# A change to a kernel

A Trainium2 kernel in Tile for eight cores. Each change is traced through the code before it is run; then its result is given, and at the end why.

## The inputs

From the reference program:

~~~python
D_MODEL = 1024
BATCH = 1
SEQ = 512
DEPTH = 1
MEM_LEN = 256
EPS = 1e-6
CONV_K = 4
GDN_HEADS = 8
GDN_DK = 128
GDN_DV = 128
GDN_DIM = GDN_HEADS * GDN_DV
GDN_CHUNK = 64
GDN_COLS = 4 * GDN_DIM + 2 * GDN_HEADS
SSM_DIM = D_MODEL
SSM_HEADDIM = 64
SSM_HEADS = SSM_DIM // SSM_HEADDIM
SSM_GROUPS = 2
SSM_HPG = SSM_HEADS // SSM_GROUPS
SSM_STATE = 128
SSM_CHUNK = 128
SSM_BC = SSM_GROUPS * SSM_STATE
SSM_COLS = 2 * SSM_DIM + 2 * SSM_BC + SSM_HEADS
MIX_DIM = GDN_DIM + SSM_DIM
IN_COLS = GDN_COLS + SSM_COLS
MEM_HEADS = 4
MEM_HEADDIM = D_MODEL // MEM_HEADS
D_FF = 4 * D_MODEL
kernel_name = "hybrid_gdn_ssd_parallel_heads_memxattn"
_drawn_inputs = setup_float32
def setup_float32(seed: int = 0) -> dict:
    key = jax.random.key(0)
    ks = jax.random.split(key, 26)
    nrm = lambda k, shape, s: jax.random.normal(k, shape, jnp.float32) * s
    gain = lambda k, n: 1.0 + 0.02 * jax.random.normal(k, (n,), jnp.float32)
    return {
        "x": nrm(ks[0], (BATCH, SEQ, D_MODEL), 1.0),
        "mem": nrm(ks[1], (BATCH, MEM_LEN, D_MODEL), 1.0),
        "norm1_w": gain(ks[2], D_MODEL),
        "w_in": nrm(ks[3], (D_MODEL, IN_COLS), D_MODEL ** -0.5),
        "gdn_conv_w": nrm(ks[4], (CONV_K, 3 * GDN_DIM), CONV_K ** -0.5),
        "gdn_a_log": jnp.log(jax.random.uniform(ks[5], (GDN_HEADS,), minval=1.0, maxval=16.0)),
        "gdn_dt_bias": _inv_softplus_dt(ks[6], GDN_HEADS),
        "gdn_norm_w": gain(ks[7], GDN_DV),
        "ssm_conv_w": nrm(ks[8], (CONV_K, SSM_DIM + 2 * SSM_BC), CONV_K ** -0.5),
        "ssm_conv_b": nrm(ks[9], (SSM_DIM + 2 * SSM_BC,), 0.02),
        "ssm_a_log": jnp.log(jax.random.uniform(ks[10], (SSM_HEADS,), minval=1.0, maxval=16.0)),
        "ssm_dt_bias": _inv_softplus_dt(ks[11], SSM_HEADS),
        "ssm_d": gain(ks[12], SSM_HEADS),
        "ssm_norm_w": gain(ks[13], SSM_DIM),
        "w_out": nrm(ks[14], (MIX_DIM, D_MODEL), MIX_DIM ** -0.5),
        "norm2_w": gain(ks[15], D_MODEL),
        "mem_norm_w": gain(ks[16], D_MODEL),
        "wq_mem": nrm(ks[17], (D_MODEL, D_MODEL), D_MODEL ** -0.5),
        "wk_mem": nrm(ks[18], (D_MODEL, D_MODEL), D_MODEL ** -0.5),
        "wv_mem": nrm(ks[19], (D_MODEL, D_MODEL), D_MODEL ** -0.5),
        "wo_mem": nrm(ks[20], (D_MODEL, D_MODEL), D_MODEL ** -0.5),
        "norm3_w": gain(ks[21], D_MODEL),
        "w_up": nrm(ks[22], (D_MODEL, D_FF), D_MODEL ** -0.5),
        "w_down": nrm(ks[23], (D_FF, D_MODEL), D_FF ** -0.5),
        "final_norm_w": gain(ks[24], D_MODEL),
    }
def setup_float32(seed=0):
    import zlib
    import numpy as np
    out = dict(_drawn_inputs(seed))
    spreads = {}
    factors = {'gdn_norm_w': 8.0,
     'ssm_conv_b': 3.402,
     'ssm_d': 7.774,
     'ssm_norm_w': 4.547,
     'norm2_w': 8.0,
     'mem_norm_w': 8.0,
     'norm3_w': 9.615,
     'final_norm_w': 8.214}
    for name, (base, spread) in spreads.items():
        noise = np.random.default_rng([zlib.crc32(name.encode()), seed]).standard_normal(out[name].shape)
        drawn = base * np.exp(spread * noise) if base else spread * noise
        out[name] = __import__('jax').numpy.asarray(drawn.astype(out[name].dtype))
    for name, factor in factors.items():
        out[name] = (out[name] * factor).astype(out[name].dtype)
    return out
def setup_inputs():
    return {k: jnp.asarray(v).astype(jnp.bfloat16) for k, v in setup_float32(0).items()}
~~~

## The kernel

This version passes the check below. Parts that the changes do not touch are left out, as marked.

~~~python
import numpy as np
from concourse import bass, mybir
ACT = mybir.ActivationFunctionType
ALU = mybir.AluOpType
AX = mybir.AxisListType
BF = mybir.dt.bfloat16
H = mybir.dt.float16
F32 = mybir.dt.float32
G8 = [list(range(8))]
EPS = 1e-6
def input_shard_spec():
    pair = ("core_a", "core_b")
    all8 = ("core_a", "core_b", "hbm")
    return {
        "mem": (None, "hbm", None),
        "wq_mem": (None, pair),
        "wk_mem": (None, pair),
        "wv_mem": (None, pair),
        "wo_mem": (pair, None),
        "w_up": (None, all8),
        "w_down": (all8, None),
        "gdn_a_log": (all8,),
# ... lines 23 to 27 left out
def kernel(tc, ins, outs):
    nc = tc.nc
    out = outs[0]
    V, S, P_, T = nc.vector, nc.scalar, nc.gpsimd, nc.tensor
    pid = nc.sync.partition_id()
    pida = nc.scalar.partition_id()
    with tc.sbuf_pool(name="sbuf", bufs=1) as pool, tc.psum_pool(name="ps", bufs=1) as psp, tc.manual_schedule():
        slot = {"foa0": "Wqk_a0", "foa1": "Wqk_a1", "h3a0": "xT", "h3a1": "decT", "dn00": "wkm", "dn01": "wvm", "dn10": "wqT", "dn11": "mem", "da00": "x0", "da01": "x1", "da10": "w_zs", "da11": "w_zg", "uT": "wqm",
                "ur": "wom", "x2T": "zraw", "xA": "ysum", "fo0": "pad_C", "fo1": "pad_B", "fwq": "rbc",
                "UW": "x0", "VK": "x1", "mn": "w_zs", "mT": "mTx", "xoT": "dtmp0", "wdn2": "x2", "wdn3": "x3", "wdn0": "w_B", "wdn1": "w_C", "x3_0": "eG", "dtmp2": "zraw",
                "ex": "pad_k", "pr": "pad_q", "prT": "pad_v", "x1b": "pad_x", "h3": "diag_k", "DR": "dtmp1",
                "x1T": "eG", "oT": "s_B", "yo": "s_C", "yg": "s_v", "ssm_a": "diag_q", "ssn": "diag_v", "ssw": "scT0"}
        for i, n in enumerate(("k", "q", "v", "x")):
            slot[f"wup{i}"] = "w_" + n
        def sb(shape, dt=BF, name=None):
            tag, bufs = slot.get(name, name), 1
            if name.startswith("th_"):
                tag, bufs = "th", 2
            elif name.startswith("sq") and name != "sqj":
                tag, bufs = "sq", 2
            return pool.tile(shape, dt, name=name, tag=tag, bufs=bufs)
        cnt = [0]
        def ps(tag, bufs, shape=(128, 512), dt=F32):
            cnt[0] += 1
            return psp.tile(list(shape), dt, name=f"ps_{tag}{cnt[0]}", tag=tag, bufs=bufs)
        psa = lambda shape=(128, 512), dt=F32: ps("a", 4, shape, dt)
        psg = lambda shape=(128, 512), dt=F32: ps("g", 2, shape, dt)
        pss = lambda shape=(128, 512), dt=F32: ps("s", 2, shape, dt)
        mm = lambda o, l, r, st=True, sp=True: T.matmul(o, lhsT=l, rhs=r, start=st, stop=sp)
# ... lines 57 to 59 left out
        x_t = [sb([128, 1024], BF, f"x{t}") for t in range(4)]
        rows1 = sb([8, 128], BF, "rows1")
        rows = sb([64, 128], BF, "rows")
        R_G, R_X, R_BC, R_CB, R_GN, R_SN, R_N2, R_N3, R_MN, NR = 0, 12, 16, 24, 27, 28, 36, 44, 52, 60
        gcw, scw, scb = ins["gdn_conv_w"], ins["ssm_conv_w"], ins["ssm_conv_b"]
        sy = nc.sync
        for t in range(4):
            sy.dma_start(out=x_t[t][:], in_=xv[t])
        S.dma_start(out=rows1[:], in_=ins["norm1_w"].rearrange("(k p) -> k p", p=128))
        S.dma_start(out=rows[R_G:R_G + 12, :], in_=gcw.rearrange("j (i c) -> j i c", i=3)[:, :, bass.ds(pida * 128, 128)])
        gidx = (pid // 4) * 128
        def wslice(name, base, idx=None):
            t = sb([128, 8, 128], BF, "w_" + name)
            off = base + (pid * 128 if idx is None else idx)
            sy.dma_start(out=t[:], in_=w[:, :, bass.ds(off, 128)])
            return t
        wk = wslice("k", 1024)
        wsm = sb([128, 8, 4], BF, "wsm")
        sy.dma_start(out=wsm[:, :, 0:1], in_=w[:, :, bass.ds(pid + 4104, 1)])
        sy.dma_start(out=wsm[:, :, 1:2], in_=w[:, :, bass.ds(pid + 4096, 1)])
        sy.dma_start(out=wsm[:, :, 2:4], in_=w[:, :, bass.ds(pid * 2 + 6672, 2)])
        hcol = sb([1, 8], BF, "hcol")
        sy.dma_start(out=hcol[:, 0:1], in_=ins["gdn_dt_bias"][:].unsqueeze(0))
        sy.dma_start(out=hcol[:, 1:3], in_=ins["ssm_dt_bias"][:].unsqueeze(0))
        sy.dma_start(out=hcol[:, 3:4], in_=ins["gdn_a_log"][:].unsqueeze(0))
        sy.dma_start(out=hcol[:, 4:6], in_=ins["ssm_a_log"][:].unsqueeze(0))
# ... lines 86 to 88 left out
        sy.dma_start(out=rows[R_X:R_X + 4, :], in_=scw[:, bass.ds(pid * 128, 128)])
        sy.dma_start(out=rows[R_BC:R_BC + 8, :], in_=scw[:, 1024:1536].rearrange("j (i c) -> j i c", i=2)[:, :, bass.ds(gidx, 128)])
        sy.dma_start(out=rows[R_CB:R_CB + 1, :], in_=scb[bass.ds(pid * 128, 128)].unsqueeze(0))
        sy.dma_start(out=rows[R_CB + 1:R_CB + 3, :], in_=scb[1024:1536].rearrange("(i c) -> i c", i=2)[:, bass.ds(gidx, 128)])
        for r, n, key in ((R_GN, 1, "gdn_norm_w"), (R_SN, 8, "ssm_norm_w"), (R_N2, 8, "norm2_w"),
                          (R_N3, 8, "norm3_w"), (R_MN, 8, "mem_norm_w")):
            sy.dma_start(out=rows[r:r + n, :], in_=ins[key].rearrange("(k p) -> k p", p=128))
        sy.dma_start(out=hcol[:, 6:8], in_=ins["ssm_d"][:].unsqueeze(0))
        wB = wslice("B", 6160, gidx)
        wC = wslice("C", 6416, gidx)
        wzs = wslice("zs", 4112)
        wzg = wslice("zg", 3072)
        x_own = sb([64, 1024], BF, "x_own")
        sy.dma_start(out=x_own[:], in_=ins["x"][0][bass.ds(pid * 64, 64), :])
        mem = sb([128, 1024], BF, "mem")
        sy.dma_start(out=mem[:], in_=ins["mem"][0])
        wkm, wvm, wqm = (sb([128, 8, 256], BF, n) for n in ("wkm", "wvm", "wqm"))
        sy.dma_start(out=wqm[:], in_=ins["wq_mem"].rearrange("(k p) c -> p k c", p=128))
        sy.dma_start(out=wkm[:], in_=ins["wk_mem"].rearrange("(k p) c -> p k c", p=128))
        sy.dma_start(out=wvm[:], in_=ins["wv_mem"].rearrange("(k p) c -> p k c", p=128))
        wom = sb([128, 2, 1024], BF, "wom")
        sy.dma_start(out=wom[:], in_=ins["wo_mem"].rearrange("(k p) c -> p k c", p=128))
        wout = sb([128, 16, 1024], BF, "wout")
        wo_v = ins["w_out"].rearrange("(k p) c -> p k c", p=128)
        for i in (2, 3, 0, 1):
            sy.dma_start(out=wout[:, 4 * i:4 * i + 4, :], in_=wo_v[:, 4 * i:4 * i + 4, :])
# ... lines 115 to 118 left out
        ones_b = sb([128, 128], BF, "ones_b")
# ... lines 120 to 127 left out
        P_.affine_select(out=idf[:], in_=idf[:], pattern=[[-1, 128]], compare_op=ALU.not_equal, fill=1.0, base=0, channel_multiplier=1)
# ... lines 129 to 134 left out
        V.tensor_copy(out=idb[:], in_=idf[:])
        V.tensor_copy(out=idh[:], in_=idf[:])
        P_.affine_select(out=Uh[:], in_=Uh[:], pattern=[[1, 128]], compare_op=ALU.is_ge, fill=0.0, base=0, channel_multiplier=-1)
        P_.affine_select(out=maskn[:], in_=maskn[:], pattern=[[1, 128]], compare_op=ALU.is_ge, fill=-30000.0, base=0, channel_multiplier=-1)
# ... lines 139 to 142 left out
        masks, Yn = [], []
        for lv in range(7):
            s = 1 << lv
            masks.append(sb([128, 64 // s, s], H, f"mask{lv}"))
            Yn.append(sb([128, 4, 128], H, f"Yn{lv}"))
            V.memset(Yn[lv][:], 0.0)
        X = sb([128, 4, 128], H, "X")
        XT = sb([128, 4, 128], H, "XT")
        P_.tensor_copy(out=X[:], in_=idh[:].unsqueeze(1).to_broadcast([128, 4, 128]))
        P_.tensor_copy(out=XT[:], in_=idh[:].unsqueeze(1).to_broadcast([128, 4, 128]))
        c1 = sb([128, 8], F32, "c1")
        tp = pss((128, 128), BF)
        T.transpose(tp[:, 0:8], rows1[:], idb[0:8, 0:8])
        V.tensor_copy(out=c1[:], in_=tp[:, 0:8])
        cT = sb([128, 60], F32, "cT")
        diag = {}
        def mkdiag(nm, r, n, bias=None):
            d = sb([128, 5 if bias is not None else 4, 128], H, "diag_" + nm)
            P_.tensor_tensor(out=d[:, 0:4], in0=idh[:].unsqueeze(1).to_broadcast([128, 4, 128]),
                             in1=cT[:, r:r + 3 * n + 1:n].unsqueeze(2).to_broadcast([128, 4, 128]), op=ALU.mult)
            if bias is not None:
                P_.tensor_tensor(out=d[:, 4], in0=idh[:], in1=cT[:, bias:bias + 1].to_broadcast([128, 128]), op=ALU.mult)
            diag[nm] = d
        def mkmask(lv):
            s = 1 << lv
            nb = 64 // s
            m = masks[lv]
            P_.memset(m[:], -1.0)
            P_.affine_select(out=m[:], in_=m[:], pattern=[[-2 * s, nb], [0, s]], compare_op=ALU.is_ge, fill=0.0, base=-s, channel_multiplier=1)
            P_.affine_select(out=m[:], in_=m[:], pattern=[[2 * s, nb], [0, s]], compare_op=ALU.is_ge, fill=0.0, base=2 * s - 1, channel_multiplier=-1)
        xT = sb([128, 8, 512], H, "xT")
        ssx = sb([128, 4], F32, "ssx")
        rsx = sb([128, 4], F32, "rsx")
        rsh = sb([128, 2, 4], H, "rsh")
        sqj = sb([128, 1024], BF, "sqj")
# ... lines 178 to 180 left out
        def xpose(t):
            tp = psa((128, 8, 128), BF)
            for k in range(8):
                T.transpose(tp[:, k, :], x_t[t][:, 128 * k:128 * k + 128], idb[:])
            V.tensor_tensor(out=xT[:, :, 128 * t:128 * t + 128], in0=tp[:], in1=c1[:].unsqueeze(2).to_broadcast([128, 8, 128]), op=ALU.mult)
            S.activation(sqj[:], x_t[t][:], ACT.Square, accum_out=ssx[:, t:t + 1])
        def projk(t):
            ts = slice(128 * t, 128 * t + 128)
            for k in range(8):
                mm(pk[:, ts], wk[:, k, :], xT[:, k, ts], k == 0, k == 7)
        def small(t):
            for k in range(8):
                mm(sm[:, t, :], xT[:, k, 128 * t:128 * t + 128], wsm[:, k, :], k == 0, k == 7)
        xpose(0)
        xpose(1)
        xpose(2)
        tp = psg((128, 128), BF)
        T.transpose(tp[:, 0:12], rows[0:12, :], idb[0:12, 0:12])
        V.tensor_scalar(out=cT[:, 0:12], in0=tp[:, 0:12], scalar1=0.5, scalar2=None, op0=ALU.mult)
        mkdiag("k", R_G + 1, 3)
        mkmask(0)
        mkdiag("q", R_G, 3)
        mkmask(1)
        xpose(3)
        S.activation(rsx[:], ssx[:], ACT.Ln, scale=1.0 / 1024, bias=epsc[:, 0:1])
        S.activation(rsx[:], rsx[:], ACT.Exp, scale=-0.5)
        V.tensor_copy(out=rsh[:, 0, :], in_=rsx[:])
        V.tensor_tensor(out=rsh[:, 1, :], in0=rsx[:], in1=rsh[:, 0, :], op=ALU.subtract)
        projk(0)
        projk(1)
        small(0)
        small(1)
        projk(2)
        small(2)
        projk(3)
        small(3)
        rp = psg((128, 4, 128))
        for t in range(4):
            for h in range(2):
                mm(rp[:, t, :], rsh[:, h, t:t + 1].to_broadcast([128, 128]), idh[:], h == 0, h == 1)
        S.activation(rbc[:], rp[:].rearrange("p t c -> p (t c)"), ACT.Copy)
        hb = sb([128, 8], F32, "hb")
        tp = pss((128, 8))
        mm(tp[:, 0:6], ones_b[0:1, :], hcol[:, 0:6])
        V.tensor_copy(out=hb[:, 0:6], in_=tp[:, 0:6])
        S.activation(coef[:, 0:1], hb[:, 3:4], ACT.Exp)
        S.activation(coef[:, 2:4], hb[:, 4:6], ACT.Exp)
        def pad_evac(nm, p):
            V.tensor_tensor(out=pads[nm][:, 3:515], in0=p[:], in1=rbc[:], op=ALU.mult)
# ... lines 230 to 234 left out
        V.tensor_tensor(out=ysm[:], in0=sm[:], in1=rsx[:].unsqueeze(2).to_broadcast([128, 4, 4]), op=ALU.mult)
        V.tensor_scalar(out=ysm[:, :, 0:1], in0=ysm[:, :, 0:1], scalar1=hb[:, 0:1], scalar2=None, op0=ALU.add)
        V.tensor_scalar(out=ysm[:, :, 1:2], in0=ysm[:, :, 1:2], scalar1=-1.0, scalar2=None, op0=ALU.mult)
        V.tensor_tensor(out=ysm[:, :, 2:4], in0=ysm[:, :, 2:4], in1=hb[:, 1:3].unsqueeze(1).to_broadcast([128, 4, 2]), op=ALU.add)
        V.scalar_tensor_tensor(out=y2[:], in0=ysm[:], scalar=-1.0, in1=ysm[:], op0=ALU.mult, op1=ALU.min)
# ... lines 240 to 243 left out
        V.tensor_scalar(out=coef[:], in0=coef[:], scalar1=-1.0, scalar2=None, op0=ALU.mult)
        V.scalar_tensor_tensor(out=sp[:], in0=ysm[:], scalar=0.0, in1=y2[:], op0=ALU.max, op1=ALU.add)
        V.tensor_tensor(out=G4[:], in0=sp[:], in1=coef[:].unsqueeze(1).to_broadcast([128, 4, 4]), op=ALU.mult)
        V.tensor_copy(out=Gh[:, 0], in_=G4[:])
        V.tensor_tensor(out=Gh[:, 1], in0=G4[:], in1=Gh[:, 0], op=ALU.subtract)
        res = {}
        class Proj:
            def __init__(self, nm, wt):
                self.nm, self.wt = nm, wt
            def a(self):
                self.p = psa()
                for k in range(4):
                    mm(self.p[:], self.wt[:, k, :], xT[:, k, :], k == 0, False)
            def b(self):
                for k in range(4, 8):
                    mm(self.p[:], self.wt[:, k, :], xT[:, k, :], False, k == 7)
            def evac(self):
                pad_evac(self.nm, self.p)
        class Conv:
            def __init__(self, nm, bias=False):
                self.nm, self.bias = nm, bias
            def pe(self):
                self.p = psa()
                for j in range(4):
                    mm(self.p[:], diag[self.nm][:, j, :], pads[self.nm][:, j:j + 512], j == 0, j == 3 and not self.bias)
                if self.bias:
                    mm(self.p[:], diag[self.nm][:, 4, :], ones_b[:, 0:1].to_broadcast([128, 512]), False, True)
            def tanh(self):
                self.th = sb([128, 512], H, "th_" + self.nm)
                S.activation(self.th[:], self.p[:], ACT.Tanh)
            def gate(self):
                o = sb([128, 512], H, "s_" + self.nm)
                V.scalar_tensor_tensor(out=o[:], in0=self.th[:], scalar=1.0, in1=self.p[:], op0=ALU.add, op1=ALU.mult)
                res[self.nm] = o
        cv = {n: Conv(n, n in "xBC") for n in ("k", "q", "v", "x", "B", "C")}
        pj = {n: Proj(n, t) for n, t in (("q", wq), ("v", wv), ("x", wx), ("B", wB), ("C", wC))}
# ... lines 280 to 287 left out
        decT_ = sb([128, 3, 4, 128], F32, "decT")
        eG_ = sb([128, 3, 4, 128], H, "eG")
        eGl = sb([128, 3, 4], F32, "eGl")
        decT = [decT_[:, f] for f in range(3)]
        eG = [eG_[:, f] for f in range(3)]
        class Decay:
            def __init__(self, f, col):
                self.f, self.col = f, col
            def pe(self):
                self.gr = psa((128, 4, 128))
                for t in range(4):
                    for h in range(2):
                        mm(self.gr[:, t, :], Gh[:, h, t, self.col:self.col + 1].to_broadcast([128, 128]), Uh[:], h == 0, h == 1)
            def mask(self):
                self.tmp = sb([128, 4, 128], F32, f"dtmp{self.f}")
                V.tensor_tensor(out=self.tmp[:], in0=self.gr[:], in1=maskn[:].unsqueeze(1).to_broadcast([128, 4, 128]), op=ALU.add)
            def rows(self):
                S.activation(eG[self.f], self.gr[:], ACT.Exp)
                S.activation(eGl[:, self.f, :], self.gr[:, :, 127], ACT.Exp)
            def exps(self):
                for t in range(4):
                    S.activation(decT[self.f][:, t, :], self.tmp[:, t, :], ACT.Exp, bias=bia[:, t, self.col:self.col + 1])
            def mask_rows(self):
                self.mask()
                self.rows()
        dec = [Decay(0, 0), Decay(1, 2), Decay(2, 3)]
        dec[0].pe()
        cv["k"].tanh()
        V.tensor_scalar(out=bia[:], in0=gcs_p[:], scalar1=-1.0, scalar2=None, op0=ALU.mult)
        V.tensor_tensor(out=bia[:, :, 0], in0=bia[:, :, 0], in1=G4[:, :, 1], op=ALU.add)
# ... lines 318 to 321 left out
        def sumsq(nm, src, eng):
            sq = sb([128, 512], BF, "sq_" + nm)
            eng.tensor_tensor(out=sq[:], in0=src[:], in1=src[:], op=ALU.mult)
            return sq
        def sumsq2(nm, sq):
            p = pss((128, 4))
            for t in range(4):
                mm(p[:, t:t + 1], sq[:, 128 * t:128 * t + 128], ones_b[:, 0:1])
            o = sb([128, 4], F32, "ssq_" + nm)
            V.tensor_scalar(out=o[:], in0=p[:], scalar1=EPS, scalar2=None, op0=ALU.add)
            return o
        sqk = sumsq("k", kT, V)
        pj["v"].a()
        KK = psg((128, 4, 128))
# ... lines 336 to 343 left out
        LT = sb([128, 4, 128], H, "LT")
# ... lines 345 to 348 left out
        tp = pss((128, 128), BF)
        T.transpose(tp[:, 0:NR], rows[0:NR, :], idb[0:NR, 0:NR])
        V.tensor_scalar(out=cT[:, 12:27], in0=tp[:, 12:27], scalar1=0.5, scalar2=None, op0=ALU.mult)
        V.tensor_copy(out=cT[:, 27:NR], in_=tp[:, 27:NR])
        mkdiag("v", R_G + 2, 3)
        mkmask(2)
        DR = sb([128, 4, 128], F32, "DR")
        vsc = sb([128, 4], F32, "vsc")
        kd = sb([128, 4, 128], H, "kd")
        kds = sb([128, 4], F32, "kds")
        VK = sb([128, 4, 256], H, "VK")
        AT = sb([128, 4, 128], H, "AT")
# ... lines 361 to 363 left out
        xdt = sb([128, 4, 2, 64], H, "xdt")
        xdtd = sb([128, 4, 2, 64], H, "xdtd")
# ... lines 366 to 368 left out
        def tok_major(src):
            p = pss((128, 4, 128), H)
            for t in range(4):
                T.transpose(p[:, t, :], src[:, 128 * t:128 * t + 128], idh[:])
            return p
        def u_ktok():
            st_["ktp"] = tok_major(kT)
        def u_ktok1():
            V.tensor_tensor(out=kds[:], in0=rk2[:], in1=decT[0][:, :, 127], op=ALU.mult)
            V.tensor_tensor(out=kd[:], in0=st_["ktp"][:], in1=kds[:].unsqueeze(2).to_broadcast([128, 4, 128]), op=ALU.mult)
            for t in range(4):
                S.activation(VK[:, t, 128:256], st_["ktp"][:, t, :], ACT.Copy, scale=egcs[:, t:t + 1])
        def u_vtok():
            st_["vtp"] = tok_major(res["v"])
        def u_vtok1():
            for t in range(4):
                S.activation(VK[:, t, 0:128], st_["vtp"][:, t, :], ACT.Copy, scale=vsc[:, t:t + 1])
        def u_KQ():
            qT = res["q"]
            st_["KQ"] = psa((128, 4, 128))
            for t in range(4):
                ts = slice(128 * t, 128 * t + 128)
                mm(st_["KQ"][:, t, :], kT[:, ts], qT[:, ts])
            P_.tensor_tensor(out=qdT[:], in0=qT[:], in1=eG[0].rearrange("p t c -> p (t c)"), op=ALU.mult)
            st_["sqq"] = sumsq("q", qT, P_)
        def u_KQ1():
            V.tensor_tensor(out=AT[:], in0=st_["KQ"][:], in1=DR[:], op=ALU.mult)
        def u_btok():
            st_["btp"] = tok_major(res["B"])
        def u_btok1():
            S.activation(Btok[:], st_["btp"][:], ACT.Copy)
        def u_xtok():
            st_["xtp"] = tok_major(res["x"])
        def u_xtok1():
            V.tensor_tensor(out=xdt[:], in0=st_["xtp"][:].rearrange("p t (j c) -> p t j c", j=2), in1=sp[:, :, 2:4].unsqueeze(3).to_broadcast([128, 4, 2, 64]), op=ALU.mult)
        def u_xtok2():
            for j in range(2):
                P_.tensor_tensor(out=xdtd[:, :, j, :], in0=xdt[:, :, j, :], in1=decT[1 + j][:, :, 127:128].to_broadcast([128, 4, 64]), op=ALU.mult)
        def u_zs():
            st_["zsp"] = psa()
            for k in range(4):
                mm(st_["zsp"][:], wzs[:, k, :], xT[:, k, :], k == 0, False)
        def u_zsb():
            for k in range(4, 8):
                mm(st_["zsp"][:], wzs[:, k, :], xT[:, k, :], False, k == 7)
        def u_zs1():
            st_["zraw"] = sb([128, 512], F32, "zraw")
            V.tensor_tensor(out=st_["zraw"][:], in0=st_["zsp"][:], in1=rbc[:], op=ALU.mult)
        def u_zs2():
            st_["thz"] = sb([128, 512], H, "th_zs")
            S.activation(st_["thz"][:], st_["zraw"][:], ACT.Tanh, scale=0.5)
        def u_zs3():
            res["zs"] = sb([128, 512], H, "s_zs")
            V.scalar_tensor_tensor(out=res["zs"][:], in0=st_["thz"][:], scalar=1.0, in1=st_["zraw"][:], op0=ALU.add, op1=ALU.mult)
        rsxh = sb([128, 4], F32, "rsxh")
        def u_zg(ts):
            if ts[0] == 0:
                st_["zgp"] = psa((128, 4, 128))
                V.tensor_scalar(out=rsxh[:], in0=rsx[:], scalar1=0.5, scalar2=None, op0=ALU.mult)
            for t in ts:
                for k in range(8):
                    mm(st_["zgp"][:, t, :], xT[:, k, 128 * t:128 * t + 128], wzg[:, k, :], k == 0, k == 7)
        def u_zg1():
            st_["thg"] = sb([128, 4, 128], H, "th_zg")
            for t in range(4):
                S.activation(st_["thg"][:, t], st_["zgp"][:, t], ACT.Tanh, scale=rsxh[:, t:t + 1])
        def u_zg2():
            res["zg"] = sb([128, 4, 128], H, "s_zg")
            V.scalar_tensor_tensor(out=res["zg"][:], in0=st_["thg"][:], scalar=1.0, in1=st_["zgp"][:], op0=ALU.add, op1=ALU.mult)
            S.preload_act_table_set("natural_log_exp_and_others")
        def u_CB():
            BT, CT = res["B"], res["C"]
            st_["CB"] = psa((128, 4, 128))
            for t in range(4):
                ts = slice(128 * t, 128 * t + 128)
                mm(st_["CB"][:, t, :], BT[:, ts], CT[:, ts])
            for j in range(2):
                P_.tensor_tensor(out=CTe[j][:], in0=CT[:], in1=eG[1 + j].rearrange("p t c -> p (t c)"), op=ALU.mult)
        def u_CB1():
            for j in range(2):
                V.tensor_tensor(out=scT[j][:], in0=st_["CB"][:], in1=decT[1 + j], op=ALU.mult)
        def u_st():
            st_["stp"] = psa((128, 3, 2, 64))
            for t in range(3):
                mm(st_["stp"][:, t], Btok[:, t, :], xdtd[:, t])
        def u_st1():
            stp = st_["stp"]
            V.tensor_copy(out=prev[:, 0], in_=stp[:, 0])
            for t in (1, 2):
                for j in range(2):
                    V.scalar_tensor_tensor(out=prev[:, t, j, :], in0=prev[:, t - 1, j, :], scalar=eGl[:, 1 + j, t:t + 1], in1=stp[:, t, j, :], op0=ALU.mult, op1=ALU.add)
        dcol = sb([128, 1], F32, "dcol")
        def u_y():
            tp = pss((128, 8))
            mm(tp[:, 0:2], ones_b[0:1, :], hcol[:, 6:8])
# ... lines 464 to 478 left out
        gdn_a = sb([128, 8, 64], H, "gdn_a")
        def exchange(dst, src, stream, **kw):
            with tc.collective(replica_groups=G8, shared_outs=[dst], sems=1, stream=stream) as cc:
                (recv,) = cc.sems
                inc = cc.remote_dma_broadcast_einops(dst, src, remote_sem=recv, **kw)
                cc.wait_inc(recv, inc, acquire=[dst])
        def u_y1():
            st_["ysum"] = sb([128, 512], F32, "ysum")
            V.scalar_tensor_tensor(out=st_["ysum"][:], in0=res["x"][:], scalar=dcol[:], in1=st_["yps"][:], op0=ALU.mult, op1=ALU.add)
        def u_y2():
            yg = sb([128, 512], H, "yg")
            V.tensor_tensor(out=yg[:], in0=st_["ysum"][:], in1=res["zs"][:], op=ALU.mult)
            exchange(ssm_a[:], yg[:].rearrange("p (s t) -> p s t", s=8), "ssm", rearrange="R p S t -> S p R t")
        ssm_m = sb([128, 1], F32, "ssm_m")
        rsm = sb([128, 1], F32, "rsm")
        mn = sb([128, 1024], H, "mn")
        wqT = sb([128, 2, 8, 128], BF, "wqT")
        mT = sb([128, 8, 128], H, "mT")
# ... lines 497 to 499 left out
        Wqk_a = [sb([128, 8, 512], H, f"Wqk_a{h}") for h in range(2)]
        def send_wqk(h):
            exchange(Wqk_a[h][:], Wqk[:, 4 * h:4 * h + 4, :].rearrange("p k m -> p (k m)"), f"wqk{h}", repeat="R p f -> S p R f")
        Wvo = sb([128, 1024], BF, "Wvo")
        Wvo_a = sb([128, 8, 1024], BF, "Wvo_a")
        def u_wqT(b):
            st_["wq", b] = psa((128, 8, 128), BF)
            for k in range(8):
                T.transpose(st_["wq", b][:, k, :], wqm[:, k, 128 * b:128 * b + 128], idb[:])
        def u_wqT0():
            S.activation(wqT[:, 0], st_["wq", 0][:], ACT.Copy)
            S.activation(sqj[:], mem[:], ACT.Square, accum_out=ssm_m[:])
        def u_rsm():
            P_.tensor_scalar(out=rsm[:], in0=ssm_m[:], scalar1=1.0 / 1024, scalar2=EPS, op0=ALU.mult, op1=ALU.add)
            P_.tensor_tensor(out=rsm[:], in0=rsm[:], in1=nhalf[:, 0:1], op=ALU.pow)
        def u_wqT1():
            S.activation(wqT[:, 1], st_["wq", 1][:], ACT.Copy)
        def u_mn():
            V.tensor_scalar(out=mn[:], in0=mem[:], scalar1=rsm[:], scalar2=None, op0=ALU.mult)
            V.tensor_scalar(out=n2s[:], in0=cT[:, R_N2:R_N2 + 8], scalar1=1.0 / 16, scalar2=None, op0=ALU.mult)
        def u_mT():
            st_["mT"] = psa((128, 8, 128), H)
            for k in range(8):
                T.transpose(st_["mT"][:, k, :], mn[:, 128 * k:128 * k + 128], idh[:])
        def u_mT1():
            V.tensor_tensor(out=mT[:], in0=st_["mT"][:], in1=cT[:, R_MN:R_MN + 8].unsqueeze(2).to_broadcast([128, 8, 128]), op=ALU.mult)
        def u_kv(i):
            if i == 0:
                st_["kvp"] = psa((128, 4, 128))
            for b in range(2):
                for k in range(8):
                    mm(st_["kvp"][:, 2 * i + b, :], (wkm, wvm)[i][:, k, 128 * b:128 * b + 128], mT[:, k, :], k == 0, k == 7)
        def u_kv1():
            S.activation(kvT[:], st_["kvp"][:], ACT.Copy)
        def u_Wqk(h):
            p = psa((128, 4, 128))
            st_["Wqk", h] = p
            for k in range(4):
                for b in range(2):
                    mm(p[:, k, :], wqT[:, b, 4 * h + k, :], kvT[:, b, :], b == 0, b == 1)
        def u_Wqk1(h):
            V.tensor_tensor(out=Wqk[:, 4 * h:4 * h + 4, :], in0=st_["Wqk", h][:], in1=n2s[:, 4 * h:4 * h + 4].unsqueeze(2).to_broadcast([128, 4, 128]), op=ALU.mult)
            if h == 0:
                send_wqk(0)
        def u_Wvo(h):
            p = psa()
            st_["Wvo", h] = p
            for b in range(2):
                mm(p[:], kvT[:, 2 + b, :], wom[:, b, 512 * h:512 * h + 512], b == 0, b == 1)
        def u_Wvo1(h):
            S.activation(Wvo[:, 512 * h:512 * h + 512], st_["Wvo", h][:], ACT.Copy)
        xoT = sb([128, 8, 64], F32, "xoT")
        def u_xo():
            st_["xo"] = psa((128, 8, 64), BF)
            for k in range(8):
                T.transpose(st_["xo"][:, k, :], x_own[:, 128 * k:128 * k + 128], idb[0:64, 0:64])
        def u_xo1():
            S.activation(xoT[:], st_["xo"][:], ACT.Copy)
        def both(*fs):
            def f():
                for g in fs:
                    g()
            return f
        def pre_v():
            P_.tensor_tensor(out=DR[:], in0=decT[0], in1=rk2[:].unsqueeze(2).to_broadcast([128, 4, 128]), op=ALU.mult)
            P_.tensor_tensor(out=vsc[:], in0=ssk[:], in1=half[:], op=ALU.pow)
            mkmask(3)
            mkdiag("x", R_X, 1, R_CB)
            mkmask(4)
            mkdiag("B", R_BC, 2, R_CB + 1)
            mkmask(5)
        def pre_c():
            mkdiag("C", R_BC + 1, 2, R_CB + 2)
            mkmask(6)
        wup = [sb([128, 2, 512], BF, f"wup{f}") for f in range(4)]
        wdn = [sb([128, 1024], BF, f"wdn{f}") for f in range(4)]
        wu_v = ins["w_up"].rearrange("(k p) c -> p k c", p=128)
        for f in range(4):
            sy.dma_start(out=wup[f][:], in_=wu_v[:, 2 * f:2 * f + 2, :])
        for f in range(4):
            sy.dma_start(out=wdn[f][:], in_=ins["w_down"][128 * f:128 * f + 128, :])
        units = [
            (cv["q"].pe, cv["q"].tanh, cv["q"].gate),
            (both(u_ktok, pre_v), both(pj["v"].evac, u_ktok1)),
            (pj["x"].a,),
            (pj["x"].b, pj["x"].evac),
            (cv["v"].pe, cv["v"].tanh, cv["v"].gate),
            (pj["B"].a,),
            (both(pj["B"].b, u_KQ), both(pj["B"].evac, u_KQ1)),
            (cv["x"].pe, both(cv["x"].tanh, pre_c), cv["x"].gate),
            (both(u_vtok, pj["C"].a), u_vtok1),
            (pj["C"].b, pj["C"].evac),
            (cv["B"].pe, cv["B"].tanh, cv["B"].gate),
            (both(u_zs, lambda: u_wqT(0)), u_wqT0, u_rsm),
            (both(u_zsb, u_xtok), u_xtok1, u_zs1, u_zs2, u_zs3),
            (cv["C"].pe, cv["C"].tanh, cv["C"].gate),
            (both(lambda: u_zg((0, 1)), lambda: u_wqT(1)), u_wqT1),
            (lambda: u_zg((2, 3)), u_zg1, u_zg2),
            (both(dec[1].pe, u_btok), both(dec[1].mask_rows, u_btok1), dec[1].exps),
            (both(dec[2].pe, u_xo), both(dec[2].mask_rows, u_mn), both(dec[2].exps, u_xtok2), u_xo1),
            (both(u_CB, u_mT), u_mT1, u_CB1),
            (u_st, u_st1),
            (lambda: u_kv(0),),
            (both(u_y, lambda: u_kv(1)), both(u_y1, u_kv1), u_y2),
            (both(lambda: u_Wqk(0)), lambda: u_Wqk1(0)),
            (both(lambda: u_Wqk(1)), lambda: u_Wqk1(1)),
            (lambda: u_Wvo(0), lambda: u_Wvo1(0)),
            (lambda: u_Wvo(1), lambda: u_Wvo1(1)),
        ]
        state_ = {"s": 0}
        def fill(n=1):
            for _ in range(n):
                s = state_["s"]
                for d in range(4, 0, -1):
                    if 0 <= s - d < len(units) and len(units[s - d]) > d:
                        units[s - d][d]()
                if s < len(units):
                    units[s][0]()
                state_["s"] = s + 1
        def level(lv):
            s = 1 << lv
            up = lambda ap: ap.rearrange("p t (b h s) -> p (t b) h s", h=2, s=s)[:, :, 0, :]
            lo = lambda ap: ap.rearrange("p t (b h s) -> p (t b) h s", h=2, s=s)[:, :, 1, :]
            up1 = lambda ap: ap.rearrange("p (b h s) -> p b h s", h=2, s=s)[:, :, 0, :]
            lo1 = lambda ap: ap.rearrange("p (b h s) -> p b h s", h=2, s=s)[:, :, 1, :]
            nb = 64 // s
            Y = psg((128, 4, nb, s))
            for t in range(4):
                mm(Y[:, t], LT[:, t, :], up1(X[:, t, :]))
            V.tensor_tensor(out=up(Yn[lv][:]).rearrange("p (t b) s -> p t b s", t=4), in0=Y[:],
                            in1=masks[lv][:].unsqueeze(1).to_broadcast([128, 4, nb, s]), op=ALU.mult)
            fill(1)
            if lv < 6:
                Xp = psg((128, 4, nb, s))
                for t in range(4):
                    mm(Xp[:, t], XT[:, t, :], up1(Yn[lv][:, t, :]))
                V.tensor_tensor(out=up(X[:]), in0=Xp[:].rearrange("p t b s -> p (t b) s"), in1=up(X[:]), op=ALU.add)
            XTp = psg((128, 4, nb, s))
            for t in range(4):
                mm(XTp[:, t], idh[:], lo1(XT[:, t, :]), True, False)
                mm(XTp[:, t], Yn[lv][:, t, :], lo1(XT[:, t, :]), False, True)
            S.activation(lo(XT[:]), XTp[:].rearrange("p t b s -> p (t b) s"), ACT.Copy)
            fill(2)
        for lv in range(7):
            level(lv)
        UW = sb([128, 4, 256], H, "UW")
        for h in range(2):
# ... lines 647 to 657 left out
        PT = sb([128, 2, 128], H, "PT")
# ... lines 659 to 661 left out
        def state(t):
            p = pss((128, 128))
            mm(p[:], kd[:, t, :], UW[:, t, 0:128], True, t == 0)
            if t > 0:
                mm(p[:], PT[:, t - 1, :], Ss[-1][:], False, True)
            s_ = sb([128, 128], H, f"S{t}")
            S.activation(s_[:], p[:], ACT.Copy)
            Ss.append(s_)
# ... lines 670 to 674 left out
        V.tensor_tensor(out=Qe[:], in0=qdT[:, 128:512].rearrange("p (t c) -> p t c", c=128), in1=qep[:], op=ALU.subtract)
# ... lines 676 to 683 left out
        def outp(h):
            for t in (2 * h, 2 * h + 1):
                mm(op[h][:, t % 2, :], AT[:, t, :], UW[:, t, 0:128], True, t == 0)
                if t > 0:
                    mm(op[h][:, t % 2, :], Qe[:, t - 1, :], Ss[t - 1][:], False, True)
        def norm(h):
            hs = slice(2 * h, 2 * h + 2)
            for t in (2 * h, 2 * h + 1):
                S.activation(sqo[:, t, :], op[h][:, t % 2, :], ACT.Square, accum_out=sso[:, t:t + 1])
            V.scalar_tensor_tensor(out=rso[:, hs], in0=ssq[:, hs], scalar=EPS * 128.0 * 128.0, in1=sso[:, hs], op0=ALU.mult, op1=ALU.add)
            S.activation(rso[:, hs], rso[:, hs], ACT.Ln, scale=1.0 / 128)
            S.activation(rso[:, hs], rso[:, hs], ACT.Exp, scale=-0.5)
        def gate(h):
            hs = slice(2 * h, 2 * h + 2)
            V.tensor_tensor(out=rso[:, hs], in0=rso[:, hs], in1=rsx[:, hs], op=ALU.mult)
            for t in (2 * h, 2 * h + 1):
                V.scalar_tensor_tensor(out=yo[:, t, :], in0=op[h][:, t % 2, :], scalar=rso[:, t:t + 1], in1=res["zg"][:, t, :], op0=ALU.mult, op1=ALU.mult)
# ... lines 701 to 713 left out
        V.tensor_scalar(out=oT[:], in0=yp[:].rearrange("p t c -> p (t c)"), scalar1=cT[:, R_GN:R_GN + 1], scalar2=0.5, op0=ALU.mult, op1=ALU.mult)
        exchange(gdn_a[:], oT[:].rearrange("p (s t) -> p s t", s=8), "gdn", rearrange="R p S t -> S p R t")
        while state_["s"] < len(units) + 3:
            fill(1)
        send_wqk(1)
        exchange(Wvo_a[:], Wvo[:], "wvo", repeat="R p f -> S p R f")
        fwq = sb([128, 256], BF, "fwq")
        for q in range(4):
            sy.dma_start(out=fwq[32 * q:32 * q + 32, :], in_=ins["final_norm_w"][256 * q:256 * q + 256].partition_broadcast(32))
        ssw = sb([128, 8, 64], H, "ssw")
        sqs = sb([128, 8, 64], BF, "sqs")
        V.tensor_tensor(out=sqs[:], in0=ssm_a[:], in1=ssm_a[:], op=ALU.mult)
        V.tensor_tensor(out=ssw[:], in0=ssm_a[:], in1=cT[:, R_SN:R_SN + 8].unsqueeze(2).to_broadcast([128, 8, 64]), op=ALU.mult)
# ... lines 727 to 734 left out
        V.tensor_tensor(out=ssn[:].rearrange("p (g r) t -> p g r t", g=2), in0=ssw[:].rearrange("p (g r) t -> p g r t", g=2),
                        in1=rsg[:].unsqueeze(2).to_broadcast([128, 2, 4, 64]), op=ALU.mult)
# ... lines 737 to 753 left out
        def warm(n):
            p = pss()
            for _ in range(n):
                mm(p[:], idb[:], ones_b[:, 0:1].to_broadcast([128, 512]))
# ... lines 758 to 886 left out
~~~

## The check

Each version is built for the chip and then run in the instruction-level simulator with its race detector on. The run must end, and the outputs must be finite and agree with the reference within bounds. A version can fail by a data race, a semaphore race, a deadlock, NaN or inf, wrong values, a read of memory that it has not written, or a refusal by the build. The simulator fills memory that was never written with NaN and refuses most reads of bytes that still belong to an earlier tile. Tile gives a tile its slot at its first write; tiles of one tag take their slots in the order in which the code first writes them, while other ready work may be reordered; a deadlock over slots is found when the kernel is built.

## Change 1, to the kernel above

~~~diff
--- before.py
+++ after.py
@@ -34,7 +34,7 @@
     with tc.sbuf_pool(name="sbuf", bufs=1) as pool, tc.psum_pool(name="ps", bufs=1) as psp, tc.manual_schedule():
         slot = {"foa0": "Wqk_a0", "foa1": "Wqk_a1", "h3a0": "xT", "h3a1": "decT", "dn00": "wkm", "dn01": "wvm", "dn10": "wqT", "dn11": "mem", "da00": "x0", "da01": "x1", "da10": "w_zs", "da11": "w_zg", "uT": "wqm",
                 "ur": "wom", "x2T": "zraw", "xA": "ysum", "fo0": "pad_C", "fo1": "pad_B", "fwq": "rbc",
-                "UW": "x0", "VK": "x1", "mn": "w_zs", "mT": "mTx", "xoT": "dtmp0", "wdn2": "x2", "wdn3": "x3", "wdn0": "w_B", "wdn1": "w_C", "x3_0": "eG", "dtmp2": "zraw",
+                "UW": "x0", "VK": "x1", "mn": "x2", "mT": "mTx", "xoT": "dtmp0", "wdn2": "x2", "wdn3": "x3", "wdn0": "w_B", "wdn1": "w_C", "x3_0": "eG", "dtmp2": "zraw",
                 "ex": "pad_k", "pr": "pad_q", "prT": "pad_v", "x1b": "pad_x", "h3": "diag_k", "DR": "dtmp1",
                 "x1T": "eG", "oT": "s_B", "yo": "s_C", "yg": "s_v", "ssm_a": "diag_q", "ssn": "diag_v", "ssw": "scT0"}
         for i, n in enumerate(("k", "q", "v", "x")):
@@ -94,12 +94,6 @@
                           (R_N3, 8, "norm3_w"), (R_MN, 8, "mem_norm_w")):
             sy.dma_start(out=rows[r:r + n, :], in_=ins[key].rearrange("(k p) -> k p", p=128))
         sy.dma_start(out=hcol[:, 6:8], in_=ins["ssm_d"][:].unsqueeze(0))
-        wB = wslice("B", 6160, gidx)
-        wC = wslice("C", 6416, gidx)
-        wzs = wslice("zs", 4112)
-        wzg = wslice("zg", 3072)
-        x_own = sb([64, 1024], BF, "x_own")
-        sy.dma_start(out=x_own[:], in_=ins["x"][0][bass.ds(pid * 64, 64), :])
         mem = sb([128, 1024], BF, "mem")
         sy.dma_start(out=mem[:], in_=ins["mem"][0])
         wkm, wvm, wqm = (sb([128, 8, 256], BF, n) for n in ("wkm", "wvm", "wqm"))
@@ -108,6 +102,12 @@
         sy.dma_start(out=wvm[:], in_=ins["wv_mem"].rearrange("(k p) c -> p k c", p=128))
         wom = sb([128, 2, 1024], BF, "wom")
         sy.dma_start(out=wom[:], in_=ins["wo_mem"].rearrange("(k p) c -> p k c", p=128))
+        wB = wslice("B", 6160, gidx)
+        wC = wslice("C", 6416, gidx)
+        wzs = wslice("zs", 4112)
+        wzg = wslice("zg", 3072)
+        x_own = sb([64, 1024], BF, "x_own")
+        sy.dma_start(out=x_own[:], in_=ins["x"][0][bass.ds(pid * 64, 64), :])
         wout = sb([128, 16, 1024], BF, "wout")
         wo_v = ins["w_out"].rearrange("(k p) c -> p k c", p=128)
         for i in (2, 3, 0, 1):
@@ -146,6 +146,7 @@
             masks.append(sb([128, 64 // s, s], H, f"mask{lv}"))
             Yn.append(sb([128, 4, 128], H, f"Yn{lv}"))
             V.memset(Yn[lv][:], 0.0)
+        maskT = sb([128, 64], H, "maskT")
         X = sb([128, 4, 128], H, "X")
         XT = sb([128, 4, 128], H, "XT")
         P_.tensor_copy(out=X[:], in_=idh[:].unsqueeze(1).to_broadcast([128, 4, 128]))
@@ -182,8 +183,10 @@
             tp = psa((128, 8, 128), BF)
             for k in range(8):
                 T.transpose(tp[:, k, :], x_t[t][:, 128 * k:128 * k + 128], idb[:])
+            S.activation(sqj[:], x_t[t][:], ACT.Square, accum_out=ssx[:, t:t + 1])
+            return tp
+        def xevac(t, tp):
             V.tensor_tensor(out=xT[:, :, 128 * t:128 * t + 128], in0=tp[:], in1=c1[:].unsqueeze(2).to_broadcast([128, 8, 128]), op=ALU.mult)
-            S.activation(sqj[:], x_t[t][:], ACT.Square, accum_out=ssx[:, t:t + 1])
         def projk(t):
             ts = slice(128 * t, 128 * t + 128)
             for k in range(8):
@@ -191,37 +194,42 @@
         def small(t):
             for k in range(8):
                 mm(sm[:, t, :], xT[:, k, 128 * t:128 * t + 128], wsm[:, k, :], k == 0, k == 7)
-        xpose(0)
-        xpose(1)
-        xpose(2)
+        mkmask(0)
+        P_.memset(maskT[:], 0.0)
+        P_.affine_select(out=maskT[:], in_=maskT[:], pattern=[[-2, 64]], compare_op=ALU.not_equal, fill=-1.0, base=0, channel_multiplier=1)
+        mkmask(1)
+        mkmask(2)
+        xevac(0, xpose(0))
+        xevac(1, xpose(1))
+        tp2 = xpose(2)
         tp = psg((128, 128), BF)
         T.transpose(tp[:, 0:12], rows[0:12, :], idb[0:12, 0:12])
         V.tensor_scalar(out=cT[:, 0:12], in0=tp[:, 0:12], scalar1=0.5, scalar2=None, op0=ALU.mult)
         mkdiag("k", R_G + 1, 3)
-        mkmask(0)
         mkdiag("q", R_G, 3)
-        mkmask(1)
-        xpose(3)
+        xevac(2, tp2)
+        tp3 = xpose(3)
         S.activation(rsx[:], ssx[:], ACT.Ln, scale=1.0 / 1024, bias=epsc[:, 0:1])
         S.activation(rsx[:], rsx[:], ACT.Exp, scale=-0.5)
         V.tensor_copy(out=rsh[:, 0, :], in_=rsx[:])
         V.tensor_tensor(out=rsh[:, 1, :], in0=rsx[:], in1=rsh[:, 0, :], op=ALU.subtract)
+        xevac(3, tp3)
         projk(0)
         projk(1)
         small(0)
         small(1)
-        projk(2)
-        small(2)
-        projk(3)
-        small(3)
+        hb = sb([128, 8], F32, "hb")
+        tp = pss((128, 8))
+        mm(tp[:, 0:6], ones_b[0:1, :], hcol[:, 0:6])
         rp = psg((128, 4, 128))
         for t in range(4):
             for h in range(2):
                 mm(rp[:, t, :], rsh[:, h, t:t + 1].to_broadcast([128, 128]), idh[:], h == 0, h == 1)
+        projk(2)
+        small(2)
+        small(3)
+        projk(3)
         S.activation(rbc[:], rp[:].rearrange("p t c -> p (t c)"), ACT.Copy)
-        hb = sb([128, 8], F32, "hb")
-        tp = pss((128, 8))
-        mm(tp[:, 0:6], ones_b[0:1, :], hcol[:, 0:6])
         V.tensor_copy(out=hb[:, 0:6], in_=tp[:, 0:6])
         S.activation(coef[:, 0:1], hb[:, 3:4], ACT.Exp)
         S.activation(coef[:, 2:4], hb[:, 4:6], ACT.Exp)
@@ -351,7 +359,6 @@
         V.tensor_scalar(out=cT[:, 12:27], in0=tp[:, 12:27], scalar1=0.5, scalar2=None, op0=ALU.mult)
         V.tensor_copy(out=cT[:, 27:NR], in_=tp[:, 27:NR])
         mkdiag("v", R_G + 2, 3)
-        mkmask(2)
         DR = sb([128, 4, 128], F32, "DR")
         vsc = sb([128, 4], F32, "vsc")
         kd = sb([128, 4, 128], H, "kd")
@@ -403,7 +410,7 @@
             V.tensor_tensor(out=xdt[:], in0=st_["xtp"][:].rearrange("p t (j c) -> p t j c", j=2), in1=sp[:, :, 2:4].unsqueeze(3).to_broadcast([128, 4, 2, 64]), op=ALU.mult)
         def u_xtok2():
             for j in range(2):
-                P_.tensor_tensor(out=xdtd[:, :, j, :], in0=xdt[:, :, j, :], in1=decT[1 + j][:, :, 127:128].to_broadcast([128, 4, 64]), op=ALU.mult)
+                V.tensor_tensor(out=xdtd[:, :, j, :], in0=xdt[:, :, j, :], in1=decT[1 + j][:, :, 127:128].to_broadcast([128, 4, 64]), op=ALU.mult)
         def u_zs():
             st_["zsp"] = psa()
             for k in range(4):
@@ -502,13 +509,14 @@
             exchange(Wqk_a[h][:], Wqk[:, 4 * h:4 * h + 4, :].rearrange("p k m -> p (k m)"), f"wqk{h}", repeat="R p f -> S p R f")
         Wvo = sb([128, 1024], BF, "Wvo")
         Wvo_a = sb([128, 8, 1024], BF, "Wvo_a")
+        def send_wvo():
+            exchange(Wvo_a[:], Wvo[:], "wvo", repeat="R p f -> S p R f")
         def u_wqT(b):
             st_["wq", b] = psa((128, 8, 128), BF)
             for k in range(8):
                 T.transpose(st_["wq", b][:, k, :], wqm[:, k, 128 * b:128 * b + 128], idb[:])
         def u_wqT0():
             S.activation(wqT[:, 0], st_["wq", 0][:], ACT.Copy)
-            S.activation(sqj[:], mem[:], ACT.Square, accum_out=ssm_m[:])
         def u_rsm():
             P_.tensor_scalar(out=rsm[:], in0=ssm_m[:], scalar1=1.0 / 1024, scalar2=EPS, op0=ALU.mult, op1=ALU.add)
             P_.tensor_tensor(out=rsm[:], in0=rsm[:], in1=nhalf[:, 0:1], op=ALU.pow)
@@ -563,8 +571,8 @@
         def pre_v():
             P_.tensor_tensor(out=DR[:], in0=decT[0], in1=rk2[:].unsqueeze(2).to_broadcast([128, 4, 128]), op=ALU.mult)
             P_.tensor_tensor(out=vsc[:], in0=ssk[:], in1=half[:], op=ALU.pow)
+            mkdiag("x", R_X, 1, R_CB)
             mkmask(3)
-            mkdiag("x", R_X, 1, R_CB)
             mkmask(4)
             mkdiag("B", R_BC, 2, R_CB + 1)
             mkmask(5)
@@ -578,33 +586,36 @@
             sy.dma_start(out=wup[f][:], in_=wu_v[:, 2 * f:2 * f + 2, :])
         for f in range(4):
             sy.dma_start(out=wdn[f][:], in_=ins["w_down"][128 * f:128 * f + 128, :])
+        def u_memsq():
+            S.activation(sqj[:], mem[:], ACT.Square, accum_out=ssm_m[:])
+            u_rsm()
+        L = lambda f, *a: (lambda: f(*a))
         units = [
-            (cv["q"].pe, cv["q"].tanh, cv["q"].gate),
-            (both(u_ktok, pre_v), both(pj["v"].evac, u_ktok1)),
+            (both(cv["q"].pe, u_memsq), cv["q"].tanh, cv["q"].gate),
+            (both(u_ktok, L(u_wqT, 0), pre_v), both(pj["v"].evac, u_ktok1), u_wqT0),
+            (both(L(u_wqT, 1), u_mn), u_wqT1),
+            (both(u_mT, u_KQ), both(u_mT1, u_KQ1)),
+            (cv["v"].pe, cv["v"].tanh, cv["v"].gate),
             (pj["x"].a,),
             (pj["x"].b, pj["x"].evac),
-            (cv["v"].pe, cv["v"].tanh, cv["v"].gate),
-            (pj["B"].a,),
-            (both(pj["B"].b, u_KQ), both(pj["B"].evac, u_KQ1)),
+            (L(u_kv, 0),),
+            (L(u_kv, 1), u_kv1),
             (cv["x"].pe, both(cv["x"].tanh, pre_c), cv["x"].gate),
-            (both(u_vtok, pj["C"].a), u_vtok1),
-            (pj["C"].b, pj["C"].evac),
+            (both(u_vtok, L(u_Wqk, 0)), both(u_vtok1, L(u_Wqk1, 0))),
+            (both(L(u_Wqk, 1), L(u_Wvo, 0)), both(L(u_Wqk1, 1), L(send_wqk, 1)), L(u_Wvo1, 0)),
+            (both(pj["B"].a, u_xtok), u_xtok1),
+            (pj["B"].b, pj["B"].evac),
+            (both(L(u_Wvo, 1), dec[1].pe), both(L(u_Wvo1, 1), send_wvo, dec[1].mask_rows), dec[1].exps),
             (cv["B"].pe, cv["B"].tanh, cv["B"].gate),
-            (both(u_zs, lambda: u_wqT(0)), u_wqT0, u_rsm),
-            (both(u_zsb, u_xtok), u_xtok1, u_zs1, u_zs2, u_zs3),
+            (pj["C"].a,),
+            (both(pj["C"].b, dec[2].pe), both(pj["C"].evac, dec[2].mask_rows), both(dec[2].exps, u_xtok2)),
+            (u_zs,),
             (cv["C"].pe, cv["C"].tanh, cv["C"].gate),
-            (both(lambda: u_zg((0, 1)), lambda: u_wqT(1)), u_wqT1),
-            (lambda: u_zg((2, 3)), u_zg1, u_zg2),
-            (both(dec[1].pe, u_btok), both(dec[1].mask_rows, u_btok1), dec[1].exps),
-            (both(dec[2].pe, u_xo), both(dec[2].mask_rows, u_mn), both(dec[2].exps, u_xtok2), u_xo1),
-            (both(u_CB, u_mT), u_mT1, u_CB1),
-            (u_st, u_st1),
-            (lambda: u_kv(0),),
-            (both(u_y, lambda: u_kv(1)), both(u_y1, u_kv1), u_y2),
-            (both(lambda: u_Wqk(0)), lambda: u_Wqk1(0)),
-            (both(lambda: u_Wqk(1)), lambda: u_Wqk1(1)),
-            (lambda: u_Wvo(0), lambda: u_Wvo1(0)),
-            (lambda: u_Wvo(1), lambda: u_Wvo1(1)),
+            (both(u_zsb, u_btok), both(u_zs1, u_btok1), u_zs2, u_zs3),
+            (L(u_zg, (0, 1)),),
+            (L(u_zg, (2, 3)), u_zg1, u_zg2),
+            (both(u_st, u_CB), both(u_st1, u_CB1)),
+            (both(u_y, u_xo), both(u_y1, u_xo1), u_y2),
         ]
         state_ = {"s": 0}
         def fill(n=1):
@@ -628,7 +639,13 @@
                 mm(Y[:, t], LT[:, t, :], up1(X[:, t, :]))
             V.tensor_tensor(out=up(Yn[lv][:]).rearrange("p (t b) s -> p t b s", t=4), in0=Y[:],
                             in1=masks[lv][:].unsqueeze(1).to_broadcast([128, 4, nb, s]), op=ALU.mult)
-            fill(1)
+            if lv == 0:
+                V.tensor_tensor(out=up(X[:]), in0=up(Yn[0][:]), in1=up(X[:]), op=ALU.add)
+                V.tensor_tensor(out=t0[:], in0=lo(LT[:]).rearrange("p (t b) s -> p t (b s)", t=4), in1=maskT[:].unsqueeze(1).to_broadcast([128, 4, 64]), op=ALU.mult)
+                V.tensor_tensor(out=lo(XT[:]), in0=t0[:].rearrange("p t b -> p (t b)").unsqueeze(2), in1=lo(XT[:]), op=ALU.add)
+                fill(3)
+                return
+            fill(2 if lv > 4 else 1)
             if lv < 6:
                 Xp = psg((128, 4, nb, s))
                 for t in range(4):
@@ -640,6 +657,7 @@
                 mm(XTp[:, t], Yn[lv][:, t, :], lo1(XT[:, t, :]), False, True)
             S.activation(lo(XT[:]), XTp[:].rearrange("p t b s -> p (t b) s"), ACT.Copy)
             fill(2)
+        t0 = sb([128, 4, 64], H, "t0")
         for lv in range(7):
             level(lv)
         UW = sb([128, 4, 256], H, "UW")
@@ -715,8 +733,6 @@
         exchange(gdn_a[:], oT[:].rearrange("p (s t) -> p s t", s=8), "gdn", rearrange="R p S t -> S p R t")
         while state_["s"] < len(units) + 3:
             fill(1)
-        send_wqk(1)
-        exchange(Wvo_a[:], Wvo[:], "wvo", repeat="R p f -> S p R f")
         fwq = sb([128, 256], BF, "fwq")
         for q in range(4):
             sy.dma_start(out=fwq[32 * q:32 * q + 32, :], in_=ins["final_norm_w"][256 * q:256 * q + 256].partition_broadcast(32))
~~~

### Trace

1. Inventory, in diff order.
   - `"mn"` moves from tag `w_zs` to tag `x2`.
   - The DMAs for `w_B`, `w_C`, `w_zs`, `w_zg` and `x_own` move behind `wom` on the sync queue.
   - New tile `maskT`, [128, 64] fp16.
   - `xpose` is split into `xpose` (transposes, Square) and `xevac` (copy to `xT`). `mkmask(0..2)` come earlier.
   - The `hb` matmul and the `rp` matmuls move among the `projk`/`small` groups.
   - `mkmask(2)` leaves its old place, and `u_xtok2` goes from Pool to Vector.
   - New `send_wvo`. The Square of `mem` goes into the new `u_memsq`, which also calls `u_rsm`.
   - `pre_v` swaps `mkdiag("x")` and `mkmask(3)`.
   - `units` is reordered to 25 entries.
   - `level(0)` gets an elementwise path with a new tile `t0`, [128, 4, 64]. Levels 5 and 6 fill 2 in the middle.
   - The two late sends leave the tail.

2. Tag `x2`, `bufs = 1`. Its tenants by the table are `x2`, `mn` and `wdn2`. Does the size fit? `x2` is [128, 1024] bf16, 2048 bytes a partition; `mn` is 1024 fp16, 2048 bytes; `wdn2` is 1024 bf16, 2048 bytes. No growth.

3. In what order are these three first written? `x2` is first, by `sy.dma_start(out=x_t[t][:], in_=xv[t])` with t = 2. The call `mn = sb([128, 1024], H, "mn")` precedes the creation of `wdn`, but the slot goes by first write. The next first write in code order is `sy.dma_start(out=wdn[f][:], in_=ins["w_down"][128 * f:128 * f + 128, :])` with f = 2, above the `units` list. `mn` is written only by `V.tensor_scalar(out=mn[:], in0=mem[:], ...)` in `u_mn`, called from `both(L(u_wqT, 1), u_mn)`, unit 2. Units run only through `fill`, and the printed calls to it are in `level` and in the later tail loop. So the order is `x2`, `wdn2`, `mn`.

4. Can `wdn2` get the slot? `x_t[2]` is read by `xpose(2)`: eight transposes and one Square. These do not depend on `mn`, so `x2` can be released and `wdn2` loaded.

5. Can `wdn2` be released before `mn` needs the slot? `wdn` holds rows of `w_down`, the second FFN weight. No printed line between its DMA and `u_mn` reads it; its use belongs to the FFN part after the printed text (lines left out). The release of a tile depends on all of its accessors, so it comes after that FFN use.

6. What does that use depend on? By hand:
   - fill 0 (s = 0): `cv["q"].pe`, then `u_memsq`, which writes `ssm_m` and `rsm`.
   - fill 1: `cv["q"].tanh`, then `u_ktok`, `u_wqT(0)`, `pre_v`.
   - fill 2: the q gate, `pj["v"].evac` and `u_ktok1`, then `u_wqT(1)` and `u_mn`. These are the three fills of `level(0)`.
   - fill 3: `u_mT` transposes `mn[:, 128*k...]` on the tensor engine.

   `u_mn` waits for the release of `wdn2`. Under `tc.manual_schedule()` Vector issues its instructions in code order, so all Vector work behind `u_mn` stops too. `mT`, `kvT`, `Wqk` and `Wvo` come out of `mn`, then the memory attention, then the FFN input that meets `w_down`. The FFN matmuls are also behind `u_mT` on the tensor engine, whose matmuls start in program order. So `mn` waits for the FFN's reads, and those wait for `mn`: a cycle.

7. Could the old tag have had the same cycle, making this reading suspect? There `mn` shared `w_zs` with `w_zs` itself and `da10`. `w_zs` is loaded early and last read in `u_zsb`, before the old `u_mn`. `da10` is not written in any printed line ahead of `u_mn`; by its name it belongs to the later stages. No load for a late stage stood between them. The other prefetches, `wdn0` on `w_B` and `wdn1` on `w_C`, have no tenant behind them that an earlier stage must write. The new fault is peculiar to `mn` on `x2`.

8. Could reordering put `mn` before `wdn2`? Tiles of one tag are first written in code order, and the context is `tc.manual_schedule()`. No line moves the `wdn` DMA loop below the fills; the diff shows it as context just above `u_memsq`. The question closes as a failure.

9. `level(0)`: is the new arithmetic right? `maskT` is 0, with -1 where p - 2b = 0. `lo(LT)` at s = 1 takes columns 2b + 1, so `t0[2b, t, b] = -LT[2b, 2b+1]`, added to `lo(XT)`, column 2b + 1. That is the transpose of the `Yn[0]` entries added to `up(X)`. Shapes: `t0` flattens to [128, 256, 1], and `lo(XT)` is [128, 256, 1]. `t0` is assigned before `level` is called, and `maskT` is written in full by `P_.memset`. This place holds.

10. Front part. `xevac(2, tp2)` follows `mkdiag("q")` in code, but its PSUM tile comes from `xpose(2)`; `c1` and `xT` are the same operands. `xevac(3, tp3)` precedes `projk(0)`. `hb` is written by `V.tensor_copy(out=hb[:, 0:6], ...)` before `coef` reads it. The placement of `sm` and `pk` is left out; no claim on them.

11. Units: are producers ahead of consumers? `res["q"]` is set at fill 2 and used by `u_KQ` at fill 3. `res["x"]` is set at fill 11 and `u_xtok` is at 12. B evacuates at 14, its conv is at 15 and its gate at 17; `u_btok` is at 20. C evacuates at 18, its conv is at 19 and its gate at 21; `u_CB` is at 23. `dec[2].exps` is at 19, then `u_xtok2`; `u_st` is at 23. `u_st1` and `u_CB1` run at 24 ahead of `u_y`. `res["zs"]` is set at 23 and read by `u_y2` at 26. `n2s` is written in `u_mn` at 2 and read at 11. `u_xtok2` on Vector reads SBUF only, both inputs from partition 0. No fault here.

12. Weighing. The only certain fault is the slot cycle on `x2`: `wdn2` takes it before `mn` and holds it to the FFN, which needs `mn`. It holds on every schedule and is found when slots are assigned at the build, before any value exists. The forecast is a deadlock.

Verdict before the run: it deadlocks (chance of passing: 3 in 100).

### Result

The version deadlocked.

~~~text
concourse.bass_interp.DeadlockException: Deadlock detected!
Tile wup3_535 (needed by I-543, InstDMACopy from kernel.py::586) is waiting for a slot of tag 'w_x' of pool 'sbuf' (bufs=1); all of that tag's slots are held by w_x_134.
If the tiles on a line above must be live at the same time, raise bufs= for their tag or give some of them another tag.
Core 0, ins I-544, InstDMACopy from kernel.py::588 deadlocked waiting for instruction I-543, InstDMACopy from kernel.py::586 to start in instruction I-544
Core 0, ins I-545, InstDMACopy from kernel.py::588 deadlocked waiting for instruction I-544, InstDMACopy from kernel.py::588 to start in instruction I-545
Core 0, ins I-546, InstDMACopy from kernel.py::588 deadlocked waiting for instruction I-545, InstDMACopy from kernel.py::588 to start in instruction I-546
Core 0, ins I-617, InstTensorScalarPtr from kernel.py::526 deadlocked waiting for instruction I-546, InstDMACopy from kernel.py::588 to start in instruction I-617
Core 0, ins I-618, InstTensorScalarPtr from kernel.py::527 deadlocked waiting for instruction I-617, InstTensorScalarPtr from kernel.py::526 to start in instruction I-618
Core 0, ins I-624, InstTensorTensor from kernel.py::640 deadlocked waiting for instruction I-618, InstTensorScalarPtr from kernel.py::527 to start in instruction I-624
Core 0, ins I-628, InstMatmult from kernel.py::531 deadlocked waiting for instruction I-617, InstTensorScalarPtr from kernel.py::526 to complete in instruction I-628
Core 0, ins I-629, InstMatmult from kernel.py::531 deadlocked waiting for instruction I-617, InstTensorScalarPtr from kernel.py::526 to complete in instruction I-629
Core 0, ins I-629, InstMatmult from kernel.py::531 deadlocked waiting for instruction I-628, Ins
~~~

## Trying a fix

Steps 3 to 8 found the misplaced `mn`: I-617, its write in `u_mn`, waits for I-546, the `wdn2` load. The printed cycle closes earlier than step 6 says: I-546 is queued behind I-543, whose `wup3` needs `w_x`, read by `pj["x"]` behind `u_mT`'s matmuls I-628 and I-629.

~~~diff
--- before.py
+++ after.py
@@ -35,5 +35,5 @@
         slot = {"foa0": "Wqk_a0", "foa1": "Wqk_a1", "h3a0": "xT", "h3a1": "decT", "dn00": "wkm", "dn01": "wvm", "dn10": "wqT", "dn11": "mem", "da00": "x0", "da01": "x1", "da10": "w_zs", "da11": "w_zg", "uT": "wqm",
                 "ur": "wom", "x2T": "zraw", "xA": "ysum", "fo0": "pad_C", "fo1": "pad_B", "fwq": "rbc",
-                "UW": "x0", "VK": "x1", "mn": "x2", "mT": "mTx", "xoT": "dtmp0", "wdn2": "x2", "wdn3": "x3", "wdn0": "w_B", "wdn1": "w_C", "x3_0": "eG", "dtmp2": "zraw",
+                "UW": "x0", "VK": "x1", "mn": "x0", "mT": "mTx", "xoT": "dtmp0", "wdn2": "x2", "wdn3": "x3", "wdn0": "w_B", "wdn1": "w_C", "x3_0": "eG", "dtmp2": "zraw",
                 "ex": "pad_k", "pr": "pad_q", "prT": "pad_v", "x1b": "pad_x", "h3": "diag_k", "DR": "dtmp1",
                 "x1T": "eG", "oT": "s_B", "yo": "s_C", "yg": "s_v", "ssm_a": "diag_q", "ssn": "diag_v", "ssw": "scT0"}
~~~

On tag `x0` the order becomes `x0`, `mn`, `UW`, each 2048 bytes a partition. `xpose(0)` ends the first before any fill, and `u_mT` ends `mn` at fill 3, before `UW` exists. No prefetch stands between them, so the cycle opens without more space. By hand, at most three tiles of PSUM tag `a` are live through the new units. The remaining risk is a hidden fault, such as too few left-out fills before `gate` reads `res["zg"]`, now set at fill 24. Chance of passing: 84 in 100.

The patched version passed the check.

The run confirms that the tag map was the whole fault that the check met: no deadlock or second fault showed on any core, though it was not run on a chip. The patch cures the fault and gives up only the change's choice of tag `x2`; `UW` now also waits for `u_mT`'s reads. The tag map also puts `da00` on tag `x0`. The try's order did not name it, and its writes are in left-out lines, so only the passing run shows that it closes no cycle there. The fear of too few left-out fills before `gate` was a guess about left-out lines, and the check did not bear it out.

## Why change 1 failed

The rule is the stated first-write order of a tag plus the queue order that the message prints: under `tc.manual_schedule()`, a tile placed behind a prefetch also inherits the waits of every load queued ahead of that prefetch. In the earlier kernel `mn` shared `w_zs`, where by the printed lines no such load came before it, so `mn` was independent of the sync queue's later waits.

On a chip. The build stops while the instructions are being ordered, so no program exists and nothing reaches a chip.

The trace in hindsight. The outcome was reached by a partly wrong cause. Step 3's order `x2`, `wdn2`, `mn` decided it, and step 6's block of the tensor engine at `u_mT` holds too. Step 4, "`x2` can be released and `wdn2` loaded", is false in its second half: the load never starts. Step 12, "`wdn2` takes it before `mn` and holds it", is false likewise. Step 6's "`u_mn` waits for the release of `wdn2`" is not the wait reported, which is for the load to start. Step 7 listed `wdn0` and `wdn1` but missed the `wup3` load ahead of them. Step 5's release after the FFN rested on left-out lines; that further cycle is likely but no run showed it, and in the patched version `mn` no longer follows `wdn2` on a tag. The patched version's run, whose other lines are unchanged, settles steps 9 to 11 for the simulator.

To carry over. When a tile moves to a tag that a prefetched weight also uses, list the tag's first writes in code order. For a prefetch that comes before the moved tile, follow its load and every load queued ahead of it to the last reader of the slot each needs, and follow the prefetched tile to its own last reader. Check that no such reader waits for the moved tile.
